# A change to a kernel

A Trainium2 kernel in raw Bass. Each change is traced through the code before it is run; then its result is given, and at the end why.

## The inputs

From the reference program:

~~~python
D_MODEL = 1024
BATCH = 1
SEQ = 1024
DEPTH = 2
DEC_BATCH = 8
DEC_SEQ = 16
PAST_LEN = 128
CHUNK = 64
N_MIXERS = 2
N_A = (DEPTH + 1) // 2
N_B = DEPTH // 2
H_A = 4
DK = D_MODEL // (2 * H_A)
DV = D_MODEL // H_A
QK_W = H_A * DK
V_W = H_A * DV
A_PROJ = 2 * QK_W + 2 * V_W + 2 * H_A
GATE_CAP = 15.0
F_BIAS = 3.0
MLP_CHUNK = 128
G_B = 4
MLP_INNER = 2 * D_MODEL
DG = MLP_INNER // G_B
D_FF = -(-8 * D_MODEL // (3 * 256)) * 256
EPS = 1e-6
kernel_name = 'hybrid_mlstm_chunkmlp_stream_step'
_drawn_inputs = setup_inputs
def setup_inputs(seed: int = 0) -> dict:
    key = jax.random.key(seed)
    ks = jax.random.split(key, 24)
    f32 = jnp.float32
    nrm = lambda k, s, sc: jax.random.normal(k, s, f32) * sc
    a_b_gate = jnp.concatenate([
        nrm(ks[8], (N_A, H_A), 0.1),
        F_BIAS + nrm(ks[9], (N_A, H_A), 0.5)], axis=-1)
    return {
        'x_prompt': nrm(ks[0], (BATCH, SEQ, D_MODEL), 1.0),
        'x_sample': nrm(ks[1], (DEC_BATCH, DEC_SEQ, D_MODEL), 1.0),
        'state_C': nrm(ks[2], (DEC_BATCH, N_A, H_A, DV, DK), 0.1),
        'state_n': nrm(ks[3], (DEC_BATCH, N_A, H_A, DK), 0.5),
        'state_m': nrm(ks[4], (DEC_BATCH, N_A, H_A), 0.5),
        'g_mix': 1.0 + nrm(ks[5], (DEPTH, D_MODEL), 0.02),
        'g_ffn': 1.0 + nrm(ks[6], (DEPTH, D_MODEL), 0.02),
        'g_final': 1.0 + nrm(ks[7], (D_MODEL,), 0.02),
        'a_w_in': nrm(ks[10], (N_A, D_MODEL, A_PROJ), D_MODEL ** -0.5),
        'a_b_gate': a_b_gate,
        'a_g_out': 1.0 + nrm(ks[11], (N_A, V_W), 0.02),
        'a_w_out': nrm(ks[12], (N_A, V_W, D_MODEL), V_W ** -0.5),
        'b_w_in': nrm(ks[13], (N_B, D_MODEL, 2 * MLP_INNER), D_MODEL ** -0.5),
        'b_g_v': 1.0 + nrm(ks[14], (N_B, MLP_INNER), 0.02),
        'b_w_s': nrm(ks[15], (N_B, G_B, MLP_CHUNK, MLP_CHUNK), MLP_CHUNK ** -0.5),
        'b_b_s': 1.0 + nrm(ks[16], (N_B, G_B, MLP_CHUNK), 0.02),
        'b_w_out': nrm(ks[17], (N_B, MLP_INNER, D_MODEL), MLP_INNER ** -0.5),
        'f_w_gu': nrm(ks[18], (DEPTH, D_MODEL, 2 * D_FF), D_MODEL ** -0.5),
        'f_w_down': nrm(ks[19], (DEPTH, D_FF, D_MODEL), D_FF ** -0.5),
    }
def setup_inputs(seed=0):
    import zlib
    import numpy as np
    out = dict(_drawn_inputs(seed))
    spreads = {}
    factors = {'g_ffn': 2.974, 'g_final': 2.865, 'a_g_out': 4.658, 'b_g_v': 2.786, 'b_b_s': 5.418}
    for name, (base, spread) in spreads.items():
        noise = np.random.default_rng([zlib.crc32(name.encode()), seed]).standard_normal(out[name].shape)
        drawn = base * np.exp(spread * noise) if base else spread * noise
        out[name] = __import__('jax').numpy.asarray(drawn.astype(out[name].dtype))
    for name, factor in factors.items():
        out[name] = (out[name] * factor).astype(out[name].dtype)
    return out
~~~

## The kernel

This version passes the check below. Parts that the changes do not touch are left out, as marked.

~~~python
from contextlib import ExitStack
import concourse.bass as bass
import concourse.mybir as mybir
from concourse.alu_op_type import AluOpType as ALU
ACT = mybir.ActivationFunctionType
F32 = mybir.dt.float32
F32R = mybir.dt.float32r
P = 128
D = 1024
KD = D // P
SEQ = 1024
DEC_B, DEC_S = 8, 16
NT = (SEQ + DEC_B * DEC_S) // P
NP = SEQ // P
TOK = NT * P
NG = 3
TG = TOK // NG
TPG = NT // NG
H, DK, DV = 4, 128, 256
QK_W, V_W = H * DK, H * DV
# ... lines 21 to 24 left out
G_B = 4
FPG = NF // G_B
# ... lines 27 to 34 stand in the diff
class WeightPhase:
    def __init__(self, before, iterations, slots, back):
# ... lines 37 to 40 left out
    def count(self, i, u, add=0):
        return i * self.n + (self.base + u + add)
# ... lines 43 to 47 left out
W_GATES = WeightPhase(None, 1, [1], [5])
W_HEADS = WeightPhase(W_GATES, H, [2, 0, 1, 2, 0, 2, 1, 0], [3, 2, 3, 3, 3, 2, 4, 3])
# ... lines 50 to 52 left out
W_BV = WeightPhase(W_HEADS, 1, [2 - u % 3 for u in range(2 * V_GROUPS)], [3] * (2 * V_GROUPS))
W_BU = WeightPhase(W_BV, NF // 4, [1, 0, 2, 0], [3, 2, 3, 2])
W_BO = WeightPhase(W_BU, KD // 2, [1, 2, 0, 2], [3, 2, 3, 2])
# ... lines 56 to 61 stand in the diff
def block_of(h, q):
    return ((X_B11, X_B12), (X_B21, X_B22))[h][q % 2]
# ... lines 64 to 76 left out
W_TENSORS = [[2, 1, 0], [1, 0, 2]]
def first_bank(c, q):
# ... lines 79 to 84 stand in the diff
    return step(i, N_POS, POS_LAYER * layer + pos + 1 - (N_POS - N_POS0 if type(i) is not int or i > 0 else 0))
def product(layer, i, kind, s):
# ... lines 87 to 97 left out
U_FREES = [n for n, (u, g) in enumerate(U_PIECES) if g == 0]
U_FREES_LAST = [0, 3, 6, 11]
SPLITS_AFTER = {8: 4, 9: 4, 10: 4, 11: 36}
def u_pieces(i):
    return (U_PIECES_LAST, U_FREES_LAST) if type(i) is int and i == NF // 4 - 1 else (U_PIECES, U_FREES)
def splits_after(n):
# ... lines 104 to 109 stand in the diff
def lo_done(n, g, k):
    return hi_done(n, g, k)
LATE = 2 * TPG
# ... lines 113 to 118 left out
def ticket(name, k=0):
    return [t for t, x in enumerate(TICKETS) if x == name][k]
# ... lines 121 to 126 left out
def build(nc, x_prompt, x_sample, state_C, state_n, state_m, g_mix, g_ffn, g_final,
# ... lines 128 to 131 left out
    with ctx:
# ... lines 133 to 136 left out
        xT = sb("xT", [P, KD, TOK])
# ... lines 138 to 141 left out
        ones = sb("ones", [P, P])
        gains = sb("gains", [P, G_ALL])
# ... lines 144 to 177 left out
        with ExitStack() as part:
            rstd_a = sb("rstd_a", [P, TOK], F32, part)
# ... lines 180 to 182 left out
        with ExitStack() as part:
# ... lines 184 to 189 left out
            dmat = pa("dmat", [P, NT, P])
# ... lines 191 to 205 left out
            pack = pa("pack", [P, H, NQ, NT])
# ... lines 207 to 230 left out
        aT = qw
# ... lines 232 to 258 left out
        ps = [ctx.enter_context(nc.psum_tensor(f"ps{b}", [P, 512], F32)) for b in range(8)]
        def bank(b, n=TG):
            return ps[b % 8][:, 0:n]
# ... lines 262 to 265 left out
        xt_pe, xt_dve, xt_act = sem("xt_pe"), sem("xt_dve"), sem("xt_act")
        gains_turned, gains_ready = sem("gains_turned"), sem("gains_ready")
        gt_rms, a_oscaled = sem("gt_rms"), sem("a_oscaled")
        raw_loaded = [sem("raw_loaded0"), sem("raw_loaded1")]
        hi_split, split, used = sem("hi_split"), sem("units_split"), sem("units_used")
# ... lines 271 to 282 left out
        n_full, n_hi, n_lo = sem("n_full"), sem("n_hi"), sem("n_lo")
# ... lines 284 to 286 left out
        gt_mm, gt_act, gt_scaled, gt_tr, gate_pe, gate_dve, gate_act = (
            sem(x) for x in ("gt_mm", "gt_act", "gt_scaled", "gt_tr", "gate_pe", "gate_dve", "gate_act"))
        a_mm, a_evac, a_sig, v_mm = sem("a_mm"), sem("a_evac"), sem("a_sig"), sem("v_mm")
        x_squared, x_root, row_inverse, row_diag = (
            sem(x) for x in ("x_squared", "x_root", "row_inverse", "row_diag"))
        row_mm, row_ready = sem("row_mm"), sem("row_ready")
# ... lines 293 to 323 left out
        def tok(t, g):
            return t[..., g * TG:(g + 1) * TG]
# ... lines 326 to 331 left out
        def left(layer, t, pos):
            half = pos % 2
# ... lines 334 to 343 left out
        def _(sp):
            def load(phase, i, u, src, width=P):
                ahead = phase.count(i, u, -1)
                if type(ahead) is not int or ahead > 0:
                    sp.wait_ge(split, ahead)
# ... lines 349 to 375 left out
            def head(h):
                def load_vo(u):
                    at = 2 * QK_W + (u % 2) * P + (V_W if u >= 4 else 0)
                    load(W_HEADS, h, u, a_in[:, :, bass.ds(h * DV + at, P)])
                for u, col in enumerate((h * DK, h * DK + QK_W)):
                    if u > 0 or type(h) is not int:
                        load(W_HEADS, h, u, a_in[:, :, bass.ds(col, P)])
                for u in (2, 3):
                    sp.wait_ge(split, W_HEADS.count(h, u, -1))
                    half = a_in[:, KH * (u - 2):KH * (u - 1), bass.ds(h * DV + 2 * QK_W, DV)]
                    sp.dma_start(wide(w_raw[W_HEADS.raw(u)]), half).then_inc(raw_loaded[W_HEADS.raw(u)], 16)
                load_vo(4)
                if type(h) is int:
                    sp.wait_ge(gate_act, 3)
                    for k in range(2):
                        sp.dma_start(row_kept[2 * k:2 * k + 2].rearrange("h q (c p) -> (h q c) p", p=P),
                                     aT[0:2 * NQ * NT, k * P:(k + 1) * P])\
                            .then_inc(rows_kept, 16)
                    sp.wait_ge(rows_kept, 32)
                    sp.wait_ge(gate_dve, 6)
                else:
                    sp.wait_ge(t_pe, h * NTICK)
                sp.dma_start(m_row, row_kept[bass.ds(h, 1), Q_M, :].to_broadcast([P, TOK])).then_inc(m_back, 16)
                sp.dma_start(qw[:, :], row_kept[bass.ds(h, 1), Q_WI, :].to_broadcast([P, TOK])).then_inc(wi_back, 16)
                if type(h) is int:
                    sp.dma_start(m_prompt[0], m_out[0:1, 0, :]).then_inc(stored, 16)
                    sp.dma_start(m_sample[:, 0, :], m_out[0:P:DEC_S, 1, :]).then_inc(stored, 16)
                else:
                    sp.wait_ge(c_stored, h * (16 * 5) + 1)
                for j in range(2):
                    sp.dma_start(c_nat[:, j, :, :], c_in[bass.ds(h, 1), j].rearrange("o v b d -> (o v) b d"))\
                        .then_inc(c_loaded, 16)
                sp.dma_start(n_nat[:, :], n_in[bass.ds(h, 1)].rearrange("o b d -> (o b) d")).then_inc(n_loaded, 16)
                load_vo(5)
                for u in range(6, 8):
                    load(W_HEADS, h, u, a_out[bass.ds(h * 2 + (u - 6), 1)].rearrange("o p n -> (o p) n"))
                sp.wait_ge(t_act, h * N_ACT + taken(ticket("cfin")))
                sp.dma_start(C_prompt[0, 0].rearrange("h (j v) d -> h v j d", j=2)[bass.ds(h, 1)]
                             .rearrange("o v j d -> (o v) j d"), c_out[:, 0:2, :]).then_inc(c_stored, 16)
                sp.dma_start(n_prompt[0, 0].rearrange("h (d o) -> h d o", o=1)[bass.ds(h, 1)]
                             .rearrange("a d o -> (a d) o"), c_out[:, 2, 0:1]).then_inc(c_stored, 16)
                sp.wait_ge(t_dve, h * N_DVE + taken(ticket("un")))
                for j in range(2):
                    sp.dma_start(c_to[bass.ds(h, 1), j].rearrange("o v b d -> (o v) b d"), c_nat[:, j, :, :])\
                        .then_inc(c_stored, 16)
                sp.dma_start(n_to[bass.ds(h, 1)].rearrange("o b d -> (o b) d"), n_nat[:, :]).then_inc(c_stored, 16)
# ... lines 422 to 424 left out
            def ffn(layer, before):
# ... lines 426 to 433 left out
                for c in range(2):
                    sp.wait_ge(split, before.end - c)
# ... lines 436 to 458 left out
            for u in range(2 * V_GROUPS):
                sp.wait_ge(split, W_BV.count(0, u, -1))
# ... lines 461 to 514 left out
        def _(pool):
# ... lines 516 to 557 left out
            def split_unit(phase, i, u, slot_free=None):
                r, s = phase.raw(u), phase.slots[u]
                if slot_free is None:
                    pool.wait_ge(used, phase.count(i, u, 1 + FREE_UNITS - phase.back[u]))
                else:
                    pool.wait_ge(*slot_free)
                pool.wait_ge(raw_loaded[r], phase.loads(i, u) * 16)
                nc.gpsimd.tensor_tensor(w_hi[s][:, :, :], w_raw[r][:, :, :],
                                        ones[:, :].unsqueeze(1).to_broadcast([P, KD, P]), ALU.mult)\
                    .then_inc(hi_split, 1)
                pool.wait_ge(hi_split, phase.count(i, u, 1))
                nc.gpsimd.tensor_tensor(w_lo[s][:, :, :], w_raw[r][:, :, :], w_hi[s][:, :, :].bitcast(F32),
                                        ALU.subtract).then_inc(split, 1)
            r, s = W_GATES.raw(0), W_GATES.slots[0]
            pool.wait_ge(raw_loaded[r], 16)
            nc.gpsimd.tensor_tensor(w_hi[s][:, :, 0:2 * H], w_raw[r][:, :, 0:2 * H],
                                    ones[:, 0:2 * H].unsqueeze(1).to_broadcast([P, KD, 2 * H]), ALU.mult)\
                .then_inc(hi_split, 1)
# ... lines 576 to 582 stand in the diff
                def lower(i, pos, src):
                    pool.wait_ge(left_hi, prepared(layer, i, pos))
# ... lines 585 to 590 left out
                with pool.Fori(0, N_FFN - 1) as i:
# ... lines 592 to 635 left out
        def _(pe):
# ... lines 637 to 650 left out
            def unit_piece(phase, u, g, b, norm=None, frees=None):
                def ready(k):
                    pe.wait_ge(n_lo, lo_done(norm, g, k))
                return passes(bank(b), phase.slots[u], range(KD), lambda k: tok(xn_hi[:, k, :], g),
                              lambda k: tok(xn_lo[:, k, :], g), True, True, g == 0 if frees is None else frees,
                              None if norm is None else ready)
            def sum_all(n, g, b=7):
                pe.wait_ge(summed, NG * (n - 1) + g + 1)
                pe.matmul(bank(b - g), ones[:, :], tok(rstd_b[:, :], g), start=True, stop=True).then_inc(r_sum, 1)
            def row_sums(n, b=6):
                for c in range(NT):
                    pe.wait_ge(summed, NG * (n - 1) + c // TPG + 1)
                    ins = pe.matmul(bank(b, NT)[:, c:c + 1], (rstd_b if n == 2 else rstd_f)[:, c * P:(c + 1) * P], ones[:, 0:1],
                                    start=True, stop=True)
                ins.then_inc(y_sum, 1)
            def gate_piece(g):
                for k in range(KD):
                    pe.wait_ge(n_lo, lo_done(0, g, k))
                    for m, (w, x) in enumerate(((w_hi, xn_hi), (w_hi, xn_lo), (w_lo, xn_hi))):
                        ins = pe.matmul(bank(GATE_BANKS[g])[0:2 * H, :], w[W_GATES.slots[0]][:, k, 0:2 * H],
                                        tok(x[:, k, :], g), start=(k == 0 and m == 0), stop=(k == KD - 1 and m == 2))
# ... lines 672 to 683 stand in the diff
                    pe.wait_ge(gains_ready, 1)
# ... lines 685 to 707 stand in the diff
                return ps[b][:, at:at + H * NT].rearrange("p (h c) -> p h c", h=H)
            def gates_turn():
                pe.wait_ge(gt_scaled, 1)
                for c in range(NT):
                    ins = pe.transpose(ps[6][:, c * 8:(c + 1) * 8], gT[0:2 * H, c * P:(c + 1) * P],
                                       ident[0:2 * H, 0:2 * H])
                ins.then_inc(gt_tr, 1)
            def gates_sums():
                pe.wait_ge(gate_dve, 1)
                for col, whole, own in ((0, tri, tri_s), (64, ones, blk)):
                    for c0, c1, m in ((0, NP, whole), (NP, NT, own)):
                        ins = pe.matmul(by_head(7, col)[:, :, c0:c1], m[:, :], lf[:, :, c0:c1], start=True, stop=True)
                ins.then_inc(gate_pe, 1)
            def gates_max():
                pe.wait_ge(gate_dve, 2)
                pe.transpose(ps[6][0:H * NT, 0:P], small[:, 2, :, :].rearrange("p h c -> p (h c)"), ident[:, :])\
                    .then_inc(gate_pe, 1)
            def gates_max_back():
                pe.wait_ge(gate_dve, 3)
                pe.transpose(ps[6][:, P:P + H * NT], aT[0:H * NT, P:2 * P], ident[0:H * NT, 0:H * NT])\
                    .then_inc(gate_pe, 1)
            def gates_last():
                pe.wait_ge(gate_dve, 4)
                for c0, c1, m in ((0, NP, last), (NP, NT, blk_last)):
                    ins = pe.matmul(by_head(6, 2 * P)[:, :, c0:c1], m[:, :], cm[:, :, c0:c1], start=True, stop=True)
                ins.then_inc(gate_pe, 1)
            def gates_decay():
                pe.wait_ge(gate_dve, 5)
                pe.matmul(ps[6][:, 0:H * DEC_B], ones[:, :], dmat[:, 0, 0:H * DEC_B], start=True, stop=True)
                pe.matmul(ps[6][0:DEC_B, P:P + H], b_first[:, :], pack[:, :, Q_DECAY, NP], start=True, stop=True)\
                    .then_inc(gate_pe, 1)
                rows = pack[:, :, :, :].rearrange("p h q c -> p (h q c)")
                n = 2 * NQ * NT
# ... lines 741 to 755 stand in the diff
                    pe.wait_ge(a_evac, h * 6 + 3 + n + 1)
                    if n == 2:
                        pe.wait_ge(a_ktok, h * 3 + 1)
                    for c in range(TPG):
                        ins = pe.transpose(bank(6 + n % 2)[:, c * P:(c + 1) * P], tok(kT[:, :], n)[:, c * P:(c + 1) * P],
                                           ident[:, :])
                    ins.then_inc(a_tr, 1)
                def v_half(c, half, begins):
                    u, b = 2 + half, HEAD_V_BANK[c]
                    if half == 0:
# ... lines 766 to 769 left out
                    for k in range(KH):
                        kk = KH * half + k
                        for m, (x, w) in enumerate(((xn_hi, w_hi), (xn_lo, w_hi), (xn_hi, w_lo))):
                            ins = pe.matmul(bank(b, DV), x[:, kk, c * P:(c + 1) * P],
                                            wide(w[W_HEADS.slots[u]])[:, k, :], start=(kk == 0 and m == 0),
# ... lines 775 to 777 left out
                    if half == 1:
                        ins.then_inc(v_mm, 1)
# ... lines 780 to 813 stand in the diff
                            pe.wait_ge(t_act, h * N_ACT + taken(t - 8))
                        else:
                            pe.wait_ge(t_dve, h * N_DVE + taken(t - 8))
                    elif t < HEAD_O_BANK:
                        pe.wait_ge(a_vtok, h * NT + NP - 2 + t + 1)
                    elif t < HEAD_O_BANK + NG:
# ... lines 820 to 822 left out
                for g in range(NG):
                    t = ticket("s", g)
                    wait_bank(t)
                    for c in range(g * TPG, (g + 1) * TPG):
                        ins = pe.matmul(bank(t)[:, (c % TPG) * P:(c % TPG + 1) * P], kT[:, c * P:(c + 1) * P],
# ... lines 828 to 848 left out
                for j in range(2):
                    for half in range(2):
                        t = ticket("us", 2 * j + half)
                        wait_bank(t)
                        pe.matmul(ps[t % 8][:, :], v_tok[:, NP, j * P:(j + 1) * P],
                                  k_blk[:, 4 * half:4 * half + 4, :], start=True, stop=True).then_inc(t_pe, 1)
# ... lines 855 to 878 left out
                pe.wait_ge(split, W_HEADS.count(h, 5, 1))
                def o_piece(g):
                    t = ticket("o", g)
                    wait_bank(t)
                    unit_piece(W_HEADS, 5, g, t).then_inc(t_pe, 1)
# ... lines 884 to 898 left out
                pe.wait_ge(split, W_HEADS.count(h, 7, 1))
# ... lines 900 to 915 left out
            def ffn(layer, n, bank_free):
# ... lines 917 to 936 left out
                def sum_first(g):
                    pe.wait_ge(summed, NG * (n - 1) + g + 1)
                    pe.matmul(bank(7 - g), ones[:, :], tok(rstd_f[:, :], g), start=True, stop=True).then_inc(r_sum, 1)
                def down(i, first):
                    for g in range(NG):
                        if g == 0:
                            pe.wait_ge(hl, step(i, 8, 7 if first else 5))
                        elif g == 1:
                            pe.wait_ge(hl, step(i, 8, 8))
                        for j in range(KD):
# ... lines 947 to 952 left out
                            elif first:
                                c, h = C_OF[m % 4]
                                pe.wait_ge(hf, FIRST_UP.index((c, m // 4 * 2 + h)) + 1)
# ... lines 956 to 975 left out
                for c, q in FIRST_UP:
                    pe.wait_ge(gs, FIRST_GATE.index((c, q)) + 1)
# ... lines 978 to 1000 left out
            def v_half(group, tiles_, h):
                u = 2 * group + h
                pe.wait_ge(split, W_BV.count(0, u, 1))
                for c in tiles_:
                    if h == 0:
                        b = V_BANK[c]
                        if c == NT - 1:
                            pe.wait_ge(bv_gelu, NT * group + V_BANK.index(b) + 1)
# ... lines 1009 to 1016 left out
                    for k in range(KH):
                        kk = KH * h + k
                        if group == 0:
                            pe.wait_ge(n_lo, lo_done(2, c // TPG, kk))
# ... lines 1021 to 1042 left out
            def u_piece(i, n):
                order, frees = u_pieces(i)
                u, g = order[n]
                if g == 0:
                    pe.wait_ge(split, W_BU.count(i, u, 1))
                pe.wait_ge(bu_gate, i * 12 + (n + 1))
                unit_piece(W_BU, u, g, n % 6, None, n in frees).then_inc(bu_mm, 1)
# ... lines 1050 to 1060 left out
            for c in range(NT):
                if c in LN_ACT:
                    pe.wait_ge(ln_act, LN_ACT.index(c) + 1)
                else:
                    pe.wait_ge(ln_dve, LN_DVE.index(c) + 1)
# ... lines 1066 to 1084 left out
            with pe.Fori(0, KD // 2) as i:
                for u in range(4):
                    j, a = u // 2, u % 2
                    pe.wait_ge(split, W_BO.count(i, u, 1))
                    for g in range(NG):
                        def ready(k):
                            pe.wait_ge(ps_lo, P_ORDER.index((g, KD * a + k)) + 1)
# ... lines 1092 to 1116 left out
            for c in range(NT):
                for half in range(2):
# ... lines 1119 to 1121 left out
                    else:
                        pe.wait_ge(yt_act if half else yt_dve, (t - 6) // 2 + 1)
                    pe.wait_ge(n_full, KD * (c // TPG + 1))
# ... lines 1125 to 1131 left out
        def _(act):
            def norm(n, gain, added):
                for g, k in BY_GROUP:
                    added(g, k)
                    out, says = (xn_hi, n_hi) if n < 4 else (x_gain, n_full)
                    act.activation(tok(out[:, k, :], g), tok(xT[:, k, :], g), ACT.Copy,
                                   scale=gains[:, gain + k:gain + k + 1]).then_inc(says, 1)
                    if k == KD - 1:
                        act.activation(sq_late[:, g, :, :], tok(xT[:, :, :], g), ACT.Square).then_inc(squared, 1)
# ... lines 1141 to 1145 left out
            def row_squares(c):
                act.wait_ge(x_loaded[c // TPG], 16 * TPG)
# ... lines 1148 to 1163 stand in the diff
                act.wait_ge(xt_dve, TPG * (g + 1))
                act.wait_ge(xt_act, TPG * (g + 1))
# ... lines 1166 to 1178 stand in the diff
                    act.wait_ge(small_loaded, 32)
                    act.activation(g_bias[:, :], g_bias[:, :], ACT.Copy, scale=1.0 / CAP).then_inc(act_step, 1)
                    act.wait_ge(act_step, 1)
                act.activation(tok(gT[0:2 * H, :], g), bank(GATE_BANKS[g])[0:2 * H, :], ACT.Tanh, bias=g_bias[:, :],
                               scale=1.0 / CAP).then_inc(gt_act, 1)
            act.wait_ge(gt_scaled, 2)
            act.activation(small[:, 1, :, :], small[:, 1, :, :], ACT.Exp, scale=-1.0).then_inc(act_step, 1)
            act.wait_ge(act_step, 2)
            act.activation(small[:, 1, :, :], small[:, 1, :, :], ACT.Ln, bias=ones[:, 0:1]).then_inc(gate_act, 1)
            act.wait_ge(gt_scaled, 3)
            act.activation(pack[:, :, Q_WI:NQ, :], pack[:, :, Q_WI:NQ, :], ACT.Exp).then_inc(gate_act, 1)
            act.wait_ge(gate_pe, 6)
            act.activation(aT[0:2 * NQ * NT, 0:2 * P], ps[7][0:2 * NQ * NT, 0:2 * P], ACT.Copy).then_inc(gate_act, 1)
            act.wait_ge(row_inverse, 1)
            act.drain().then_inc(c_stored, 1)
            with act.Fori(0, H) as h:
                for c in range(NT):
                    act.wait_ge(v_mm, h * NT + (c + 1))
                    act.activation(v_tok[:, c, 0:DV], bank(HEAD_V_BANK[c], DV), ACT.Copy, scale=r_v[:, c:c + 1])\
                        .then_inc(a_vtok, 1)
                for g in range(NG):
                    act.wait_ge(a_oscaled, h * 6 + g + 1)
                    act.activation(tok(sig_o[:, 0, :], g), bank(HEAD_O_BANK + g), ACT.Sigmoid).then_inc(a_sig, 1)
                for c in range(NT):
                    if c == 0 or c == NP:
                        act.wait_ge(a_dargs, h * 2 + (1 if c < NP else 2))
                    act.activation(dmat[:, c, :], dmat[:, c, :], ACT.Exp, bias=cur[:, Q_A, c:c + 1], scale=-1.0)\
                        .then_inc(a_exp, 1)
                for k in range(4):
                    t = ticket("ctr", k)
                    act.wait_ge(t_pe, h * NTICK + t + 1)
                    act.activation(c_smp[:, 2 * k:2 * k + 2, 0:DV],
                                   ps[t % 8][:, :].rearrange("p (b v) -> p b v", b=2), ACT.Copy).then_inc(t_act, 1)
                t = ticket("nt")
                act.wait_ge(t_pe, h * NTICK + t + 1)
                act.activation(c_smp[:, :, DV], ps[t % 8][:, 0:DEC_B], ACT.Copy).then_inc(t_act, 1)
# ... lines 1215 to 1217 left out
                act.activation(c_out[:, 2, 0:1], state[:, NP, DV:DV + 1], ACT.Copy).then_inc(act_step, 1)
                act.wait_ge(t_pe, h * NTICK + t + 1)
                act.activation(c_out[:, 0:2, :], ps[t % 8][:, 0:DV].rearrange("p (j v) -> p j v", j=2), ACT.Copy)\
# ... lines 1221 to 1230 left out
                act.activation(nstat[:, 3, :], nstat[:, 2, :], ACT.Sqrt).then_inc(a_sqrt, 1)
                for g in range(NG):
                    t = ticket("o", g)
                    act.wait_ge(a_oscaled, h * 6 + 3 + g + 1)
                    act.activation(tok(sig_o[:, 1, :], g), bank(t), ACT.Sigmoid).then_inc(t_act, 1)
            def ffn(layer, n, gain, added, free):
                def round_left(i, pos, src, *slot_free):
                    act.wait_ge(*slot_free)
                    act.activation(left(layer, w_hi, pos), src, ACT.Copy).then_inc(left_hi, 1)
                def round_first(pos, *slot_free):
                    c, half = (pos // 2 % 2, pos % 2) if pos < 8 else (pos % 2, pos // 2 % 2)
                    act.wait_ge(f_loaded[c], 16 * (3 * N_FFN * layer + pos // 4 + 1))
                    round_left(0, pos, raw_half(c, half), *slot_free)
                def block_hi(q):
                    for k in range(KD):
                        added(LAST_GROUP[q], k)
                        act.activation(xs_hi[:, q // 2, block_of(k // KH, q), k % KH, :], quart(xT[:, k, :], q),
                                       ACT.Copy, scale=gains[:, gain + k:gain + k + 1]).then_inc(x_his, 1)
                def squares(g):
                    act.activation(sq_ffn[g], tok(xT[:, :, :], g), ACT.Square).then_inc(squared, 1)
                def sum_hi(s, x, *ready):
                    act.wait_ge(*ready)
                    act.activation(xs_hi[:, s, x, :, :], xs_lo32[:, s, x, :, :], ACT.Copy)\
# ... lines 1254 to 1287 left out
                def keep_p1(i, kind):
                    for s in range(2):
# ... lines 1290 to 1293 left out
                        act.activation(piece_of(hg_hi32, s, 0), bank(4 * s, QT), ACT.Copy).then_inc(p1_kept, 1)
# ... lines 1295 to 1342 left out
                for s in range(2):
                    act.wait_ge(x_diff, 2 * layer + s + 1)
                    for k in range(KH):
                        t1 = xs_lo32[:, s, X_T1, k, :]
                        act.activation(t1, t1, ACT.Copy, scale=gains[:, gain + k:gain + k + 1]).then_inc(x_t1, 1)
# ... lines 1348 to 1374 left out
            def gelu_v(group, at, n):
                act.wait_ge(bv_mm, at * NT + (n + 1) if type(at) is not int else NT * at + n + 1)
# ... lines 1377 to 1435 left out
            def late_squares(g, ks):
                act.activation(sq_late[:, g, ks, :], tok(xT[:, ks, :], g), ACT.Square).then_inc(squared, 1)
            for g, k in BY_GROUP:
                finished_group(g, k)
                act.activation(tok(x_gain[:, k, :], g), tok(xT[:, k, :], g), ACT.Copy,
                               scale=gains[:, G_FINAL + k:G_FINAL + k + 1]).then_inc(n_full, 1)
# ... lines 1442 to 1460 left out
        def _(dve):
# ... lines 1462 to 1474 left out
            def add_late(g, part):
# ... lines 1476 to 1479 left out
                elif part == 1:
# ... lines 1481 to 1483 left out
            def lower(n, gain, g, k):
                dve.wait_ge(n_hi, hi_done(n, g, k))
                dve.scalar_tensor_tensor(tok(xn_lo[:, k, :], g), tok(xT[:, k, :], g), gains[:, gain + k:gain + k + 1],
                                         tok(xn_hi[:, k, :], g).bitcast(F32), ALU.mult, ALU.subtract).then_inc(n_lo, 1)
            def block_lo(layer, gain, q, k):
                at = (slice(None), q // 2, block_of(k // KH, q), k % KH, slice(None))
# ... lines 1490 to 1505 stand in the diff
            for _ in range(8):
# ... lines 1507 to 1516 stand in the diff
            dve.tensor_tensor(dmat[:, :, :], ident[:, :].unsqueeze(1).to_broadcast([P, NT, P]),
                              r_v[:, :].unsqueeze(2).to_broadcast([P, NT, P]), ALU.mult).then_inc(row_diag, 1)
            def times_rms(out, b, g):
                return dve.tensor_tensor(out, bank(b), tok(rstd_a[:, :], g), ALU.mult)
            def q_evac(h, g):
                dve.wait_ge(a_mm, h * 9 + g + 1)
                dve.scalar_tensor_tensor(tok(qT[:, :], g), bank(g), float(DK) ** -0.5, tok(rstd_a[:, :], g),
                                         ALU.mult, ALU.mult).then_inc(a_evac, 1)
            def k_evac(h, g):
                dve.wait_ge(a_mm, h * 9 + 3 + g + 1)
                times_rms(tok(kT[:, :], g), 3 + g, g).then_inc(a_evac, 1)
            lf, tmp, a, cm = (small[:, k, :, :] for k in range(4))
            bt, mp, mt, mn = (small[:, k, :, :] for k in range(4, 8))
# ... lines 1530 to 1536 stand in the diff
            dve.wait_ge(gt_tr, 1)
            link(dve.tensor_copy(gtok[:, :, :].rearrange("p c g -> p (c g)"), ps[6][:, 0:NT * 2 * H]))
            ig = gtok[:, :, 0:H].rearrange("p c h -> p h c")
            fg = gtok[:, :, H:2 * H].rearrange("p c h -> p h c")
            link(dve.tensor_scalar(lf, fg, -1.0, None, ALU.mult))
# ... lines 1542 to 1562 stand in the diff
            link(dve.tensor_copy(cml, ps[6][:, 2 * P:2 * P + H * NT].rearrange("p (h c) -> p h c", h=H)))
            link(dve.memset(mp[:, :, 0:1], 0.0))
# ... lines 1565 to 1571 left out
            link(dve.tensor_tensor(pack[:, :, Q_M, :], mp, cm, ALU.max))
            dve.tensor_copy(pack[:, :, Q_A, :], a)
            dve.tensor_copy(m_out[:, 0, :], mn[:, :, NP - 1])
            link(dve.tensor_copy(m_out[:, 1, :], mn[:, :, NP]))
            dve.tensor_tensor(pack[:, :, Q_WI, :], mp, pack[:, :, Q_M, :], ALU.subtract)
# ... lines 1577 to 1579 left out
            dve.tensor_tensor(pack[:, :, Q_DECAY, :], mp, ml, ALU.subtract).then_inc(gt_scaled, 1)
            dve.wait_ge(gate_act, 2)
            dve.tensor_tensor(dmat[:, 0, 0:H * DEC_B].rearrange("p (h b) -> p h b", h=H),
                              b_first[:, :].unsqueeze(1).to_broadcast([P, H, DEC_B]),
                              pack[:, :, Q_DECAY, NP].unsqueeze(2).to_broadcast([P, H, DEC_B]), ALU.mult)\
                .then_inc(gate_dve, 1)
            dve.wait_ge(gate_pe, 5)
# ... lines 1587 to 1590 left out
            dve.memset(v_tok[:, :, DV:DV + 1], 1.0).then_inc(gate_dve, 1)
            dve.wait_ge(gate_dve, 6)
# ... lines 1593 to 1595 left out
            def head(h):
# ... lines 1597 to 1628 left out
                for g in range(NG):
                    dve.wait_ge(a_mm, h * 9 + 6 + g + 1)
# ... lines 1631 to 1635 left out
                dve.tensor_tensor(dmat[:, NP, :], rows[:, NP, :], tri_s[:, :], ALU.add).then_inc(a_dargs, 1)
                dve.wait_ge(wi_back, h * 16 + 16)
                hlink(dve.tensor_tensor(qw[:, :], qT[:, :], qw[:, :], ALU.mult))
                for g in range(NG):
                    t = ticket("s", g)
                    dve.wait_ge(t_pe, h * NTICK + t + 1)
                    dve.wait_ge(a_exp, h * NT + TPG * (g + 1))
# ... lines 1643 to 1685 left out
                for g in range(NG):
                    part = num[:, g * TPG:(g + 1) * TPG, 0:DV]
                    dve.tensor_tensor(part, part, std.unsqueeze(2)[:, g * TPG:(g + 1) * TPG, :]
                                      .to_broadcast([P, TPG, DV]), ALU.mult).then_inc(a_fac, 1)
# ... lines 1690 to 1954 left out
            for c in range(NT):
# ... lines 1956 to 1961 left out
                if c >= 7:
                    dve.wait_ge(mx_act, 2 * TPG * (c - 6))
                    dve.wait_ge(mx_dve, 2 * TPG * (c - 6))
# ... lines 1965 to 1981 left out
            for n in range(12):
                gate_u(NF // 4 - 1, n)
                for g, f in splits_after(n):
                    dve.wait_ge(ps_hi, P_ORDER.index((g, f)) + 1)
# ... lines 1986 to 2034 left out
~~~

## The check

Each version is built for the chip and then run in the instruction-level simulator with its race detector on. The run must end, and the outputs must be finite and agree with the reference within bounds. A version can fail by a data race, a semaphore race, a deadlock, NaN or inf, wrong values, a read of memory that it has not written, or a refusal by the build. The simulator fills memory that was never written with NaN and refuses most reads of bytes that still belong to an earlier tile.

## Change 1, to the kernel above

~~~diff
--- before.py
+++ after.py
@@ -27,8 +27,9 @@
 D_FF = 2816
 EPS = 1e-6
 BIG = 1e30
-GATE_BANKS = [3, 4, 5]
-ROW_BANKS = [2, 6, 7]
+IN_BANK = list(range(8)) + [0, 1, 2, 3] + [4, 6, 7, 3, 1, 2]
+GATE_BANKS = [5, 3, 4]
+ROW_PARTS = [(6, 0, 0, 3), (7, 0, 3, 3), (6, 384, 6, 1), (7, 384, 7, 1), (5, 384, 8, 1)]
 FREE_UNITS = 5
 G_OUT, G_MIX, G_FFN, G_FINAL, G_V, G_ALL = 0, KD, 3 * KD, 5 * KD, 6 * KD, 6 * KD + NF
 Q_A, Q_M, Q_WI, Q_EMT, Q_WS, Q_DECAY, NQ = 0, 1, 2, 3, 4, 5, 6
@@ -56,6 +57,7 @@
 V_ROUNDS = [range(0, 5), range(5, NT)]
 V_BANK = [0, 1, 2, 3, 4, 5, 6, 7, 4]
 VW = 2 * P
+GATE_STEPS = [(0, 0, 2), (0, 0, 4), (0, 1, 1), (0, 1, 3), (1, 1, 5)]
 KH = KD // 2
 QT = TOK // 4
 X_B11, X_T2, X_T1, X_T3, X_B21, X_B22, X_B12, X_T4, N_X = 0, 1, 2, 3, 4, 5, 6, 6, 7
@@ -79,6 +81,8 @@
     return 4 * (q // 2) + C_OF.index((c, q % 2))
 def finished(s, o):
     return FINALS.index((s, o)) + 1
+def in_before(b, t=18):
+    return max(n for n in range(t) if IN_BANK[n] == b)
 def step(i, each, add):
     return i * each + (add if type(i) is int else each + add)
 def prepared(layer, i, pos):
@@ -104,6 +108,7 @@
     done = sum(v for k, v in SPLITS_AFTER.items() if k < n)
     return P_ORDER[done:done + SPLITS_AFTER.get(n, 0)]
 LAST_K = KD - 1
+TURN_WITH = [(2, 3, 4), (3, 4, 6)]
 PLAIN_NORMS = [0, 2]
 def hi_done(n, g, k):
     return KD * NG * PLAIN_NORMS.index(n) + BY_GROUP.index((g, k)) + 1
@@ -576,7 +581,9 @@
             pool.wait_ge(hi_split, 1)
             nc.gpsimd.tensor_tensor(w_lo[s][:, :, 0:2 * H], w_raw[r][:, :, 0:2 * H],
                                     w_hi[s][:, :, 0:2 * H].bitcast(F32), ALU.subtract).then_inc(split, 1)
-            with pool.Fori(0, H) as h:
+            for u in range(8):
+                split_unit(W_HEADS, 0, u, (n_lo, KD * NG) if u == 1 else None)
+            with pool.Fori(1, H) as h:
                 for u in range(8):
                     split_unit(W_HEADS, h, u)
             def ffn(layer):
@@ -672,12 +679,23 @@
                         if g == 0 and k == 0 and m == 0:
                             ins.then_inc(used, 1)
                 ins.then_inc(gt_mm, 1)
+            def turned_in(b, t=2 * NT):
+                n = in_before(b, t)
+                pe.wait_ge(xt_act if n % 2 else xt_dve, n // 2 + 1)
+            def first_query(g):
+                pe.wait_ge(split, W_HEADS.count(0, 0, 1))
+                turned_in(g)
+                unit_piece(W_HEADS, 0, g, g, None, g == NG - 1).then_inc(a_mm, 1)
             pe.wait_ge(const_ok, 1)
             for c in range(NT):
                 if c == TPG:
                     pe.wait_ge(rows_loaded, 16 * 5)
                     pe.transpose(ps[6][:, 0:G_ALL], gain_rows[:, :], ident[0:G_ALL, 0:G_ALL])\
                         .then_inc(gains_turned, 1)
+                if c == 2 * TPG:
+                    pe.wait_ge(split, 1)
+                    turned_in(GATE_BANKS[0], 2 * c)
+                    gate_piece(0)
                 if c % TPG == 0:
                     pe.wait_ge(x_loaded[c // TPG], 16 * TPG)
                 if c == TPG:
@@ -685,23 +703,23 @@
                 for half in range(2):
                     t = 2 * c + half
                     if t >= 8:
-                        pe.wait_ge(xt_act if half else xt_dve, (t - 8) // 2 + 1)
+                        turned_in(IN_BANK[t], t)
                     for k in range(4):
-                        ins = pe.transpose(ps[t % 8][:, k * P:(k + 1) * P],
+                        ins = pe.transpose(ps[IN_BANK[t]][:, k * P:(k + 1) * P],
                                            x_in[:, c, (4 * half + k) * P:(4 * half + k + 1) * P], ident[:, :])
                     ins.then_inc(xt_pe, 1)
-                if c == 2 * TPG - 1:
-                    pe.wait_ge(split, 1)
-                    pe.wait_ge(xt_act, c + 1)
-                    gate_piece(0)
-            pe.wait_ge(xt_dve, NT)
-            pe.wait_ge(xt_act, NT)
-            for g in (1, 2):
-                gate_piece(g)
+            first_query(0)
+            turned_in(GATE_BANKS[1])
+            gate_piece(1)
+            first_query(1)
+            turned_in(GATE_BANKS[2])
+            gate_piece(2)
             pe.wait_ge(row_diag, 1)
-            for g in range(NG):
-                pe.matmul(bank(ROW_BANKS[g]), ones[:, :], tok(dmat[:, :, :].rearrange("p c t -> p (c t)"), g),
-                          start=True, stop=True).then_inc(row_mm, 1)
+            for b, at, c, count in ROW_PARTS:
+                if b != GATE_BANKS[0]:
+                    turned_in(b)
+                pe.matmul(ps[b][:, at:at + count * P], ones[:, :], dmat[:, c:c + count, :], start=True, stop=True)\
+                    .then_inc(row_mm, 1)
             lf = small[:, 0, :, :]
             cm = small[:, 3, :, :]
             def by_head(b, at):
@@ -741,15 +759,6 @@
                 for k in range(2):
                     ins = pe.transpose(ps[7][0:n, k * P:(k + 1) * P], rows[:, k * n:(k + 1) * n], ident[:, :])
                 ins.then_inc(gate_pe, 1)
-            def between(n):
-                if n == 1:
-                    gates_turn()
-                elif n == 3:
-                    gates_sums()
-                elif n == 4:
-                    gates_max()
-                elif n == 5:
-                    gates_max_back()
             def head(h):
                 first = type(h) is int
                 def turn(n):
@@ -780,34 +789,38 @@
                 for u in range(2):
                     pe.wait_ge(split, W_HEADS.count(h, u, 1))
                     for g in range(NG):
-                        if first and u == 0 and g == 2:
-                            pe.wait_ge(row_ready, NG)
+                        if first and u == 0:
+                            if g == 2:
+                                first_query(g)
+                            continue
                         pe.wait_ge(wd_add, h * 24 + (3 * u + g + 1))
+                        if first:
+                            pe.wait_ge(gt_act, GATE_BANKS.index(3 * u + g) + 1)
                         unit_piece(W_HEADS, u, g, 3 * u + g).then_inc(a_mm, 1)
-                        if first:
-                            between(3 * u + g)
+                        if first and g == 0:
+                            gates_turn()
+                gate_steps = (gates_sums, gates_max, gates_max_back, gates_last, gates_decay)
                 for rnd, tiles_ in enumerate(V_ROUNDS):
                     for half in range(2):
                         if rnd == 0:
                             pe.wait_ge(split, W_HEADS.count(h, 2 + half, 1))
                         for c in tiles_:
                             v_half(c, half, rnd == half and c == tiles_[0])
-                            if rnd == 0 and half == 0:
-                                if first and c == 0:
-                                    gates_last()
-                                elif first and c == 4:
-                                    gates_decay()
-                                elif not first and c % 2 == 0:
-                                    turn(c // 2)
-                            elif first and rnd == 0 and 1 <= c <= 3:
-                                if c == 1:
-                                    pe.wait_ge(gate_dve, 6)
-                                    pe.wait_ge(gate_act, 3)
-                                turn(c - 1)
+                            if first:
+                                if (rnd, half, c) in GATE_STEPS:
+                                    gate_steps[GATE_STEPS.index((rnd, half, c))]()
+                            elif rnd == 0 and half == 0 and c % 2 == 0:
+                                turn(c // 2)
+                if first:
+                    pe.wait_ge(gate_dve, 6)
+                    pe.wait_ge(gate_act, 3)
+                    turn(0)
                 pe.wait_ge(split, W_HEADS.count(h, 4, 1))
                 for g in range(NG):
                     pe.wait_ge(a_vtok, h * NT + (HEAD_O_BANK + g + 1))
                     unit_piece(W_HEADS, 4, g, HEAD_O_BANK + g).then_inc(a_mm, 1)
+                    if first and g < 2:
+                        turn(g + 1)
                 def wait_bank(t):
                     if t >= 8:
                         if TICKETS[t - 8] in BY_ACT:
@@ -1148,16 +1161,15 @@
                 if c >= 2:
                     act.wait_ge(x_squared, c - 1)
                 act.activation(sq_junk[c % 2], x_in[:, c, :], ACT.Square, accum_out=r_v[:, c:c + 1]).then_inc(x_squared, 1)
-            for g, ahead, after in ((0, (0, 1), ()), (1, (), (2, 3, 4)), (2, (), (5, 6))):
-                for c in ahead:
-                    row_squares(c)
+            for g in range(NG):
+                if g == 0:
+                    row_squares(0)
+                    row_squares(1)
                 for c in range(g * TPG, (g + 1) * TPG):
                     act.wait_ge(xt_pe, 2 * c + 2)
                     act.activation(xT[:, 4:8, c * P:(c + 1) * P],
-                                   ps[(2 * c + 1) % 8][:, :].rearrange("p (k t) -> p k t", k=4), ACT.Copy)\
+                                   ps[IN_BANK[2 * c + 1]][:, :].rearrange("p (k t) -> p k t", k=4), ACT.Copy)\
                         .then_inc(xt_act, 1)
-                for c in after:
-                    row_squares(c)
                 if g == 0:
                     act.wait_ge(const_ok, 1)
                     act.wait_ge(gains_ready, 1)
@@ -1166,13 +1178,14 @@
                 for k in range(KD):
                     act.activation(tok(xn_hi[:, k, :], g), tok(xT[:, k, :], g), ACT.Copy,
                                    scale=gains[:, G_MIX + k:G_MIX + k + 1]).then_inc(n_hi, 1)
-            row_squares(7)
-            row_squares(8)
+            for c in range(2, NT):
+                row_squares(c)
             act.wait_ge(x_squared, NT)
             act.activation(r_v[:, :], r_v[:, :], ACT.Sqrt, bias=eps_t[:, :], scale=1.0 / D).then_inc(x_root, 1)
-            for g in range(NG):
-                act.wait_ge(row_mm, g + 1)
-                act.activation(tok(rstd_a[:, :], g), bank(ROW_BANKS[g]), ACT.Copy).then_inc(row_ready, 1)
+            for n, (b, at, c, count) in enumerate(ROW_PARTS):
+                act.wait_ge(row_mm, n + 1)
+                act.activation(rstd_a[:, c * P:(c + count) * P], ps[b][:, at:at + count * P], ACT.Copy)\
+                    .then_inc(row_ready, 1)
             for g in range(NG):
                 act.wait_ge(gt_rms, g + 1)
                 if g == 0:
@@ -1490,16 +1503,10 @@
                 dve.wait_ge(x_his, 40 * layer + KD * q + k + 1)
                 dve.scalar_tensor_tensor(xs_lo[at], quart(xT[:, k, :], q), gains[:, gain + k:gain + k + 1],
                                          xs_hi[at].bitcast(F32), ALU.mult, ALU.subtract).then_inc(x_los, 1)
-            def turned(g):
-                for c in range(g * TPG, (g + 1) * TPG):
-                    dve.wait_ge(xt_pe, 2 * c + 1)
-                    dve.tensor_copy(xT[:, 0:4, c * P:(c + 1) * P],
-                                    ps[(2 * c) % 8][:, :].rearrange("p (k t) -> p k t", k=4)).then_inc(xt_dve, 1)
-                if g == 0:
-                    dve.wait_ge(gains_turned, 1)
-                    dve.tensor_copy(gains[:, :], ps[6][:, 0:G_ALL]).then_inc(gains_ready, 1)
-                    dve.wait_ge(gains_ready, 1)
-                dve.wait_ge(xt_dve, TPG * (g + 1))
+            def turned(c):
+                dve.wait_ge(xt_pe, 2 * c + 1)
+                dve.tensor_copy(xT[:, 0:4, c * P:(c + 1) * P],
+                                ps[IN_BANK[2 * c]][:, :].rearrange("p (k t) -> p k t", k=4)).then_inc(xt_dve, 1)
             for _ in range(6):
                 dve.drain().then_inc(wd_add, 1)
                 dve.drain().then_inc(bo_add, 1)
@@ -1507,10 +1514,17 @@
                 dve.drain().then_inc(d_add[0], 1)
                 dve.drain().then_inc(d_add[1], 1)
             dve.drain().then_inc(a_fac, 1)
+            for c in range(TPG):
+                turned(c)
+            dve.wait_ge(gains_turned, 1)
+            dve.tensor_copy(gains[:, :], ps[6][:, 0:G_ALL]).then_inc(gains_ready, 1)
+            dve.wait_ge(gains_ready, 1)
             for g in range(NG):
-                turned(g)
+                dve.wait_ge(xt_dve, TPG * (g + 1))
                 for k in range(KD):
                     lower(0, G_MIX, g, k)
+                    if g < NG - 1 and k in TURN_WITH[g]:
+                        turned(TPG * (g + 1) + TURN_WITH[g].index(k))
             dve.wait_ge(x_root, 1)
             dve.reciprocal(r_v[:, :], r_v[:, :]).then_inc(row_inverse, 1)
             dve.wait_ge(row_inverse, 1)
@@ -1530,7 +1544,7 @@
             for g in range(NG):
                 piece = bank(GATE_BANKS[g])[0:2 * H, :]
                 dve.wait_ge(gt_mm, g + 1)
-                dve.wait_ge(row_ready, g + 1)
+                dve.wait_ge(row_ready, g + 1 if g < NG - 1 else len(ROW_PARTS))
                 dve.tensor_tensor(piece, piece, tok(rstd_a[0:2 * H, :], g), ALU.mult).then_inc(gt_rms, 1)
             dve.wait_ge(gt_act, NG)
             dve.tensor_scalar(gT[0:2 * H, :], gT[0:2 * H, :], CAP, None, ALU.mult).then_inc(gt_scaled, 1)
@@ -1542,21 +1556,21 @@
             dve.tensor_tensor(tmp, lf, fg, ALU.max).then_inc(gt_scaled, 1)
             for g in range(NG):
                 q_evac(0, g)
+            k_evac(0, 0)
+            k_evac(0, 1)
             dve.wait_ge(gate_act, 1)
             link(dve.tensor_scalar(lf, fg, 0.0, None, ALU.min))
             dve.tensor_tensor(lf, lf, tmp, ALU.subtract).then_inc(gate_dve, 1)
+            k_evac(0, 2)
             dve.wait_ge(gate_pe, 1)
             link(dve.tensor_copy(bt, ps[7][:, 0:H * NT].rearrange("p (h c) -> p h c", h=H)))
             dve.tensor_tensor(a, ig, bt, ALU.subtract).then_inc(gate_dve, 1)
-            k_evac(0, 0)
             dve.wait_ge(gate_pe, 2)
             link(dve.tensor_copy(aT[0:H * NT, 0:P], ps[6][0:H * NT, 0:P]))
             dve.tensor_tensor_scan(aT[0:H * NT, P:2 * P], reset[:, :], aT[0:H * NT, 0:P], -BIG, ALU.min, ALU.max)\
                 .then_inc(gate_dve, 1)
-            k_evac(0, 1)
             dve.wait_ge(gate_pe, 3)
             dve.tensor_copy(cm, ps[6][:, P:P + H * NT].rearrange("p (h c) -> p h c", h=H)).then_inc(gate_dve, 1)
-            k_evac(0, 2)
             dve.wait_ge(gate_pe, 4)
             bl, cml = tmp, lf
             link(dve.tensor_copy(bl, ps[7][:, 64:64 + H * NT].rearrange("p (h c) -> p h c", h=H)))
~~~

### Trace

**Step 1. Inventory.**
- Constants: `IN_BANK` (18 input turns to banks), `GATE_BANKS` [5,3,4], `ROW_PARTS` (banks 6, 7, 6, 7, 5), `GATE_STEPS`, `in_before`, `TURN_WITH`.
- Pool: head 0 is peeled. Its unit 1 waits `n_lo` instead of `used`.
- PE input: `turned_in`, `first_query`, gate piece 0 before tile 6, and five row matmuls.
- PE head 0: query pieces 0 and 1 come early, K waits `gt_act`, gate steps move to `GATE_STEPS`, and turns move after the V rounds.
- ACT: bank names, `row_squares` later, and five row copies.
- DVE: `turned(c)` interleaved with `lower`, `row_ready` 1, 2, 5, and K evacuations reordered.

**Step 2. Input banks.** The banks for t=8..17 are 0,1,2,3,4,6,7,3,1,2. For t=8, `in_before(0,8)`=0, giving `xt_dve`>=1. For t=13 (bank 6), n=6, giving `xt_dve`>=4. For t=15 (bank 3), n=11, giving `xt_act`>=6. For t=17 (bank 2), n=10, giving `xt_dve`>=6. Even turns are read by DVE and odd ones by ACT, both in c order, so n//2+1 is the right count. The gains in bank 6 are covered by the retained `gains_ready` wait before t=6.

**Step 3. Can the interleaved DVE order stall?** DVE lowers group 0 k=0..2, then turns tile 3, which needs `xt_pe`>=7. PE produces that from the first loads and gains alone. PE then stops before tile 6 in `gate_piece(0)`, needing `n_lo` up to 8. DVE reaches this after tiles 4 and 5, whose transposes are already issued. DVE next needs `n_hi` for group 1. ACT gives it after `xt_dve`>=6 and `xt_act`>=6. Tiles 6 to 8 then wait for PE turns whose banks are free. No cycle arises here. `lower` reads group g columns while `turned` writes group g+1, so the bytes are disjoint.

**Step 4. Early queries.** `first_query(0)` needs two splits and bank 0 (n=8, `xt_dve`>=5). Group 0's `xn_lo` was awaited by gate piece 0. Query 1 uses bank 1 (n=16, `xt_dve`>=9) after gate piece 1 awaited group 1. Query 2 uses bank 2 (n=17, `xt_act`>=9) after gate piece 2. `a_mm` rises 1, 2, 3 as `q_evac` expects. The removed `row_ready` wait belonged to old row bank 2, which rows no longer use.

**Step 5. Row parts.** The tiles covered are 0-2, 3-5, 6, 7 and 8, so all nine land in `rstd_a`. Each output is at most 384 columns and ends at 384 or 512. Who orders the second write to bank 6? ACT may read part 0 at `row_mm`>=1, while PE issues `(6, 384, 6, 1)` behind only `turned_in(6)`, an old input read. The same holds for bank 7. For bank 5, DVE multiplies gate piece 0 after `row_ready`>=1, and the fifth matmul may still be running. The columns are disjoint, but the Trainium skill's PSUM page says two engines in one bank and quadrant collide even at disjoint columns. Nothing printed closes this. Overlap depends on timing: ACT's bank 7 copy starts at `row_mm` 2, with only a 128-column matmul before PE returns to bank 7. It stays open as a possible bank conflict.

**Step 6. K banks.** K pieces use banks 3, 4 and 5. The waits are `gt_act`>=2, 3 and 1, matching GATE_BANKS positions 1, 2 and 0. The third tanh needs `row_ready` 5, so the part in bank 5 has been read before K piece 2. `gates_turn` waits `gt_scaled` 1, after all tanh results, and DVE provides it without needing PE. `gt_tr` then lets DVE reach the evacuations, and `a_mm` 4 and 5 come without further gate steps.

**Step 7. Gate chain against the V rounds.** The loop order is rnd, half, c. `gates_sums` comes after (0,0,2), `gates_max` after (0,0,4), `gates_max_back` after (0,1,1) and `gates_last` after (0,1,3). They raise `gate_pe` to 1, 2, 3, 4. The last step, `gates_decay`, moved from (0,0,4) to after (1,1,5) and raises `gate_pe` to 5 and 6. Before it PE must pass tiles 5, 6, 7, 8 of (rnd 1, half 0), and tile 5 of half 1.

What do those tiles need? `HEAD_V_BANK` and the waits under `if half == 0:` are left out, but printed waits constrain the banks. The O pieces wait `a_vtok` >= `HEAD_O_BANK + g + 1` for bank `HEAD_O_BANK + g`, so those tiles sit in the bank of their own number. `wait_bank` for t < HEAD_O_BANK waits `h * NT + NP - 2 + t + 1` = 7+t. The last tile count is 9, so t ends at 2 and HEAD_O_BANK is 3. Tiles 3, 4, 5 are thus in 3, 4, 5, and tiles 6, 7, 8 in 0, 1, 2. Banks 6 and 7 hold gate work and turns, so round 0's tiles 0, 1, 2 must also be in banks 0, 1, 2.

**Step 8. Tile 6, half 0, head 0.** It reuses bank 0, holding tile 0's finished V sum since (0,1,0). That sum leaves through ACT's copy to `v_tok`, which increments `a_vtok`. The copy is inside `act.Fori(0, H)`. In front of that loop ACT executes `act.wait_ge(gate_pe, 6)`, with no omitted lines between. `gate_pe` 6 comes from `gates_decay`, behind tile 6 on the same PE queue.

So PE at tile 6 waits for `a_vtok`>=1, ACT waits for `gate_pe`>=6, and PE reaches that increment only after tile 6. Before the change the decay step stood after tile 4 in round 0, so ACT was released before round 1. The cycle does not depend on timing. If the unseen line had no such wait, tile 6 would instead overwrite tile 0's unread sum; the passing version needed the wait.

**Step 9. Remaining places.** Pool unit 1 waits `n_lo`>=24, after every read by `lower`, and that count is reached before any head step. The turns after V wait `gate_dve` 6 and `gate_act` 3, also behind the stuck point. `row_squares(2..8)` run before the `x_squared`>=NT wait, with the count intact.

**Step 10. Weighing.** The bank sharing of step 5 comes earlier in the run but is conditional on overlap or on a bank-level check. The PE and ACT cycle of step 8 is met on every schedule, resting on an inferred bank map with strong support. The forecast is that PE halts at V tile 6 of head 0 and ACT before its head loop, with a bank race the main alternative.

Verdict before the run: it deadlocks (chance of passing: 12 in 100).

### Result

The version failed with a data race.

~~~text
PsumBankConflict: PSUM bank conflict (core 0): Activation READ(ps6) and the earlier PE WRITE(ps6) both use PSUM bank 6, partitions 0-31, and nothing orders them: the earlier instruction is PE instruction #196 and engine Activation is only synchronized with PE instructions through #194.
Prior Instruction I-1510 :  PE Matmult wait:S[xt_act]>=7 out=[dt.float32@ps6_set+384:[[512, 128], [1, 128]]] in=[dt.float32@dmat_set+768:[[1152, 128], [1, 128]], dt.float32@ones_set:[[128, 128], [1, 128]]] start_tensor_calc=True stop_tensor_calc=True tile_size=(128, 128) tile_position=(0, 0)  update:S[row_mm]++1
Current Instruction I-9783 : ACT Activation wait:S[row_mm]>=1 out=[dt.float32@rstd_a_set:[[1152, 128], [1, 384]]] in=[dt.float32@ps6_set:[[512, 128], [1, 384]], 0, 1, 0] func=ActivationFunctionType.Copy  update:S[row_ready]++1
~~~

## Trying a fix

Step 5 left this open: ACT's read of ps6 at `row_mm`>=1 has no order against PE #196, the `(6, 384, 6, 1)` matmul. Banks 7 and 5 share the slip. PE needs `row_ready` 1 and 2, DVE 5. Step 8's likely cycle needs decay before tile 6.

~~~diff
--- before.py
+++ after.py
@@ -58,5 +58,5 @@
 V_BANK = [0, 1, 2, 3, 4, 5, 6, 7, 4]
 VW = 2 * P
-GATE_STEPS = [(0, 0, 2), (0, 0, 4), (0, 1, 1), (0, 1, 3), (1, 1, 5)]
+GATE_STEPS = [(0, 0, 2), (0, 0, 4), (0, 1, 1), (0, 1, 3), (0, 1, 4)]
 KH = KD // 2
 QT = TOK // 4
@@ -716,5 +716,7 @@
             gate_piece(2)
             pe.wait_ge(row_diag, 1)
-            for b, at, c, count in ROW_PARTS:
+            for n, (b, at, c, count) in enumerate(ROW_PARTS):
+                if n in (2, 3):
+                    pe.wait_ge(row_ready, n - 1)
                 if b != GATE_BANKS[0]:
                     turned_in(b)
@@ -1545,5 +1547,5 @@
                 piece = bank(GATE_BANKS[g])[0:2 * H, :]
                 dve.wait_ge(gt_mm, g + 1)
-                dve.wait_ge(row_ready, g + 1 if g < NG - 1 else len(ROW_PARTS))
+                dve.wait_ge(row_ready, len(ROW_PARTS))
                 dve.tensor_tensor(piece, piece, tok(rstd_a[0:2 * H, :], g), ALU.mult).then_inc(gt_rms, 1)
             dve.wait_ge(gt_act, NG)
~~~

PE writes banks 6 and 7 again only after ACT has read their first parts, and DVE touches bank 5 only after all five copies. ACT's copies need only `row_mm`, so these waits close no cycle. `gates_decay` after (0, 1, 4) needs nothing from ACT's head loop, so `gate_pe` reaches 6 before tile 6. The main risk is a buffer shared in left-out lines, such as `sq_junk` or slot 0, now that unit 1 splits earlier and the squares run later. Chance of passing: 66 in 100.

The patched version passed the check.

The run confirms that the added waits order the reuse of banks 6 and 7 and the sharing of bank 5. This is a cure in the simulator; the patched version was not run on a chip. It gives up the overlap of DVE's first gate multiply with the later row copies, and the late place of `gates_decay`. That move rests on left-out lines and was not tested alone, so it may be more order than needed.

## Why change 1 failed

The Trainium skill's PSUM page sets the unit of order: two engines must be kept apart per bank and 32-partition quadrant, even at disjoint columns. The kernel before the change met this with `ROW_BANKS = [2, 6, 7]` beside `GATE_BANKS = [3, 4, 5]`: each row matmul had a bank of its own. On a chip the harm comes when the accesses overlap: an error and mostly wrong data for the reader. Such an overlap is likely here, but was not run.

The trace in hindsight. Step 5 reached the exact pair, then left it "open as a possible bank conflict". Step 10 called it "conditional on overlap or on a bank-level check" and ranked a later stall above it. The message reports a pair that "nothing orders", so a missing order is enough, whatever the overlap. Step 5 had already compared the count with the later matmul and found no wait between them, which was enough for a certain verdict. The pair also comes first: ACT makes these copies before the gates and the head loop, while the stall of step 8 is at V tile 6.

Step 8's cycle was not run. The printed lines support it, given the bank map that step 7 inferred, but the patched version moved `gates_decay` together with the other edits. Its pass neither confirms nor refutes the cycle.

To carry over. When a change packs several matmul outputs into one PSUM bank, check each reader on another engine against every matmul into that bank and quadrant, not only the one whose columns it reads. Either the reader's wait covers the matmul, or the matmul waits for the reader to finish, as the patched PE does with `row_ready`. A pair with neither order is a certain failure of this check, whatever the timing.
